# A change to a kernel

A Trainium2 kernel in raw Bass. Each change is traced through the code before it is run; then its result is given, and at the end why.

## The inputs

From the reference program:

~~~python
D_MODEL = 1024
BATCH = 1
SEQ = 512
DEPTH = 2
DEC_BATCH = 8
DEC_SEQ = 4
PAST_LEN = 2048
PAGE_SIZE = 128
N_AB_LAYERS = (DEPTH + 1) // 2
N_C_LAYERS = DEPTH // 2
A_HEADS = 8
A_HEAD_DIM = 64
A_WIDTH = A_HEADS * A_HEAD_DIM
Q_BLOCK = 128
B_WIDTH = D_MODEL // 2
B_CONV = 3
AB_IN_WIDTH = 3 * A_WIDTH + A_HEADS + 3 * B_WIDTH
AB_OUT_WIDTH = A_WIDTH + B_WIDTH
C_HEADS = 8
C_KEY_DIM = 128
C_VAL_DIM = 128
C_QK_WIDTH = C_HEADS * C_KEY_DIM
C_V_WIDTH = C_HEADS * C_VAL_DIM
C_CONV = 4
C_CONV_WIDTH = 2 * C_QK_WIDTH + C_V_WIDTH
C_IN_WIDTH = C_CONV_WIDTH + C_V_WIDTH + 2 * C_HEADS
C_CHUNK = 64
D_FF = 2816
NORM_EPS = 1e-6
DT_MIN = 1e-3
DT_MAX = 1e-1
kernel_name = 'fox_shortconv_gdn_macaron_decode_step'
~~~

The reference program's inputs, by name, type and shape:

~~~text
x_prompt: float32 [1, 512, 1024]
x_sample: float32 [8, 4, 1024]
cache_a_k: float32 [1, 160, 128, 8, 64]
cache_a_v: float32 [1, 160, 128, 8, 64]
cache_a_logf: float32 [1, 160, 128, 8]
page_table: int32 [8, 16]
state_b_conv: float32 [1, 8, 2, 512]
state_c_conv: float32 [1, 8, 3, 3072]
state_c_S: float32 [1, 8, 8, 128, 128]
norm_g: float32 [2, 6, 1024]
ffn_w_gate: float32 [2, 2, 1024, 2816]
ffn_w_up: float32 [2, 2, 1024, 2816]
ffn_w_down: float32 [2, 2, 2816, 1024]
ab_w_in: float32 [1, 1024, 3080]
ab_b_f: float32 [1, 8]
ab_conv_w: float32 [1, 3, 512]
ab_w_out: float32 [1, 1024, 1024]
c_w_in: float32 [1, 1024, 4112]
c_conv_w: float32 [1, 4, 3072]
c_a_log: float32 [1, 8]
c_dt_bias: float32 [1, 8]
c_norm_w: float32 [1, 128]
c_w_out: float32 [1, 1024, 1024]
~~~

## The kernel

This version passes the check below. Parts that the changes do not touch are left out, as marked.

~~~python
from contextlib import ExitStack
import numpy as np
import concourse.bass as bass
from concourse import mybir
from concourse.alu_op_type import AluOpType as ALU
F32 = mybir.dt.float32
F32R = mybir.dt.float32r
I32 = mybir.dt.int32
ACT = mybir.ActivationFunctionType
AX = mybir.AxisListType
P = 128
D_MODEL = 1024
KD = D_MODEL // P
SEQ = 512
DEC_B = 8
DEC_S = 4
NS = DEC_B * DEC_S
T = SEQ + NS
# ... lines 19 to 21 left out
KF = D_FF // P
# ... lines 23 to 27 left out
A_HEADS = 8
A_DIM = 64
A_WIDTH = A_HEADS * A_DIM
NP = A_HEADS // 2
PAGE = 128
PAGES = 2048 // PAGE
B_WIDTH = D_MODEL // 2
B_CONV = 3
MB = B_WIDTH // P
# ... lines 37 to 42 stand in the diff
LEVELS = 7
STAGES = {
    "tensor": (
        (
# ... lines 47 to 76 left out
    "gpsimd": (
# ... lines 78 to 80 left out
        (
            "ab_zeros",
        ),
        (
            "c_constants_ready", "samples_staged",
        ),
    ),
# ... lines 88 to 94 stand in the diff
    with stack:
        sems = {}
        def sem(name):
            if name not in sems:
                sems[name] = stack.enter_context(nc.semaphore(name))
            return sems[name]
        top = [0]
        nth = {}
        for both, even, odd in STAGES.values():
# ... lines 104 to 106 left out
        def reached(name):
            engine = [x for x in STAGES if name in sum(STAGES[x], ())][0]
            passed.append(engine)
            assert passed.count(engine) == nth[name], name
            return 1
        def place(name, shape, dt, at=None):
# ... lines 113 to 119 left out
        xT, _ = place("xT", [P, KD, T], F32)
        hd_hi, at_hd = place("hd_hi", [P, KD, T], F32R)
        hd_lo, _ = place("hd_lo", [P, KD, T], F32R)
        h_hi, at_h = place("h_hi", [P, KF, T], F32R)
        h_lo, _ = place("h_lo", [P, KF, T], F32R)
        raw, _ = place("w_raw", [P, RAW, KU * P], F32)
        w_hi, _ = place("w_hi", [P, 2, KU * P], F32R)
        w_lo, _ = place("w_lo", [P, 2, KU * P], F32R)
        scr, _ = place("scratch", [P, 4, T], F32)
        ident, _ = place("ident", [P, P], F32)
        ones, _ = place("ones", [P, P], F32)
        gains, _ = place("gains", [P, DEPTH * 6 * KD], F32)
        rb, at_rb_free = place("rstd_rows", [P, T], F32)
        small, _ = place("small", [P, 64], F32)
        primer, _ = place("primer", [1, len(PRIMED_SEMS)], F32)
        y_ffn, _ = place("y_ffn", [P, KD, T], F32, at=at_hd)
        y_mix, _ = place("y_mix", [P, KD, T], F32, at=at_h)
        causal, _ = place("causal", [P, P], F32)
        before, _ = place("pages_before", [P, P], F32)
        same_b, _ = place("same_sample", [P, DEC_B], F32)
        new_mask, _ = place("new_key_mask", [NS, NS], F32)
        k_rows_s, at_krs = place("k_rows_sample", [NS, A_WIDTH], F32)
        small2, _ = place("c_small_2", [P, 104], F32)
        proj, _ = place("ab_proj", [P, 24, T], F32, at=at_h)
        at_free = [at_h + 24 * T * 4]
        def ab(name, shape, dt=F32, at=None):
            t, off = place(name, shape, dt, at=at_free[0] if at is None else at)
            if at is None:
                at_free[0] += (int(np.prod(shape[1:])) * 4 + 31) // 32 * 32
            return t, off
        aug_q, _ = ab("aug_q", [P, SEQ])
        aug_k, _ = ab("aug_k", [P, SEQ])
        q_st, at_qst = ab("q_staged", [P, T])
        k_st, at_kst = ab("k_staged", [P, T])
        v_st, at_vst = ab("v_staged", [P, T])
        k_rows, _ = ab("k_rows", [P, PT, P])
        v_rows, _ = ab("v_rows", [P, PT, P])
        probs, at_probs = ab("probs", [P, 2, SEQ])
        probs_t, at_probs_t = ab("probs_turned", [P, 2, SEQ])
        logf_t, _ = ab("logf_by_head", [A_HEADS, T])
        cum, _ = ab("cum_by_head", [A_HEADS, T])
# ... lines 161 to 167 stand in the diff
        b_tail, _ = ab("b_tail", [P, MB, 2 + DEC_B * 2])
        assert at_free[0] <= at_h + 2 * KF * T * 4, at_free
        seg, _ = ab("segment_ones", [A_HEADS, T], at=at_vst)
        pages_f, _ = ab("logf_pages", [P, PAGE, A_HEADS], at=at_probs)
        pages_c, _ = ab("cum_pages", [P, A_HEADS, PAGE], at=at_probs_t)
        b_rows, _ = ab("b_state_rows", [DEC_B * 2, B_WIDTH], at=at_kst)
        bw_rows, _ = ab("b_weight_rows", [B_CONV * MB, P], at=at_qst)
# ... lines 175 to 184 stand in the diff
        b_hist = tiny_ab[:, 8:8 + 64]
        b_w = tiny_ab[:, 72:72 + B_CONV * MB]
        ck_new = tiny_ab[0:NS, 88:96]
# ... lines 188 to 194 left out
        sm_dec = tiny_ab[:, 160:192]
        inv_dec = tiny_ab[:, 192:224]
        s_new = tiny_ab[0:NS, 224:256]
        p_new = tiny_ab[0:NS, 256:288]
        dg_dec = tiny_ab[0:NS, 288:320]
        m_dec = tiny_ab[0:NS, 320:321]
        qkv, _ = place("c_qkv", [P, 24, T], F32, at=at_h)
        z_t, _ = place("c_z", [P, 8, T], F32, at=at_h + 24 * T * 4)
        at_free[0] = at_h + 32 * T * 4
        incl, _ = ab("incl", [P, P])
        later, _ = ab("later", [P, P])
        halves_m, _ = ab("half_masks", [P, LEVELS, P])
        incl_s, _ = ab("incl_sample", [NS, NS])
        same_s, _ = ab("same_sample_tokens", [NS, NS])
        own_s, _ = ab("own_tokens", [NS, DEC_B])
        c_w, _ = ab("c_conv_weights", [P, 96])
        s_all0, at_s0 = ab("states_0", [P, GH, DEC_B, P])
        stage_s, at_stage_s = ab("samples_staged", [P, 24, NS])
        assert at_free[0] <= at_h + 2 * KF * T * 4, at_free[0] - at_h
        hist_rows, _ = ab("c_state_rows", [24, 3072], at=at_s0)
        cw_rows, _ = ab("c_weight_rows", [96, P], at=at_s0 + 12288)
        conv_acc, _ = ab("conv_acc", [P, 2, 3 + SEQ + 7 * DEC_B], at=at_s0)
        tail, _ = ab("c_tail", [P, 24, 27], at=at_s0 + 4608)
        hist, _ = ab("c_history", [P, 24 * 24], at=at_s0 + 12800)
        s_all1, _ = ab("states_1", [P, GH, DEC_B, P], at=at_h)
        s_all = (s_all0, s_all1)
        s_turned, _ = ab("states_turned", [P, GH, DEC_B, P], at=at_h + 16384)
        kd_m, _ = ab("kd_masked", [NS, 2, DEC_B, P], at=at_h + 32768)
        kq_s, _ = ab("kq_sample", [P, 2, GH, NS], at=at_h + 40960)
        s_final, _ = ab("final_states", [P, GH, P], at=at_rb_free)
        tail_rows, _ = ab("tail_rows", [27, 3072], at=at_hd)
# ... lines 226 to 239 left out
        ba_t, _ = ab("ba_by_feature", [P, T], at=at_stage_s)
        c_small, _ = place("c_small", [P, 512], F32, at=at_krs)
# ... lines 242 to 253 left out
        rows_p, _ = place("rows_prompt", [P, PT, D_MODEL], F32, at=at_h)
        rows_s, _ = place("rows_sample", [NS, D_MODEL], F32, at=at_h + PT * D_MODEL * 4)
        gain_rows, _ = place("gain_rows", [DEPTH * 6 * KD, P], F32, at=at_h + (PT + 1) * D_MODEL * 4)
        ps = stack.enter_context(nc.psum_tensor("ps", [P, 8, 512], F32))
# ... lines 258 to 266 left out
        def gemm(name, kind, quads, nk, source, one_first=None):
            order.append(name)
            n0 = gemms[order[-2]]["end"] if len(order) > 1 else 0
            first = n0 + (1 if one_first is not None else 0)
# ... lines 271 to 280 left out
        def plain(w, at=0):
# ... lines 282 to 312 left out
        def sp_gemm(e, g, only=None):
# ... lines 314 to 332 left out
        def act_split(e, n, i, nk):
# ... lines 334 to 338 left out
            e.copy(w_hi[:, n % 2, 0:nk * P], raw[:, n % RAW, 0:nk * P]).then_inc(sem("w_hi_ready"), 1)
# ... lines 340 to 363 left out
        def pe_gate_up(e, g):
            m0 = gate_up_count(g)
            with e.Fori(0, g["quads"]) as i:
                for j in range(4):
                    n = g["first"] + j
                    m = m0 + j // 2
                    if j % 2 == 0 and m >= 2:
                        e.wait_ge(sem("hidden_ready"), PRIMED + i * 2 + (m - 1))
                    elif j % 2 == 0:
                        e.wait_ge(sem("hidden_ready"), PRIMED + i * 2)
                    pe_unit(e, n, i, KD, hd_hi, hd_lo, 0, 4 * (m % 2) + 2 * (j % 2), True, True, None)
        def act_gate_up(e, g):
            m0 = gate_up_count(g)
            e.preload_act_table(ACT.Silu)
            def body(i, last):
                for j in range(4):
                    n = g["first"] + j
                    act_split(e, n + 2, i, nk_of(n + 2 + 4 * (g["quads"] - 1)) if last else KD)
                    if j % 2:
                        m = m0 + j // 2
                        e.wait_ge(sem("unit_done"), i * 4 + (n + 1))
                        e.activation(halves(scr[:, m % 2, :]), cols(4 * (m % 2)), ACT.Silu).then_inc(sem("silu_ready"), 1)
                        e.wait_ge(sem("hidden_ready"), PRIMED + i * 2 + (m + 1))
                        e.copy(h_hi[:, bass.ds(i * 2 + j // 2, 1), :],
                               scr[:, 2 + m % 2:3 + m % 2, :]).then_inc(sem("h_hi_ready"), 1)
# ... lines 389 to 516 left out
        def chain(e, ins):
            count["v"] += 1
            ins.then_inc(sem("vector_small"), 1)
            e.wait_ge(sem("vector_small"), count["v"])
# ... lines 521 to 528 left out
        def dve_norm(e, r):
# ... lines 530 to 535 left out
            e.tensor_scalar(dg[:, SEQ:T], ident[:, P - NS:P], rstd[:, 4:5], None, ALU.mult).then_inc(sem("diag_ready"), 1)
        def act_norm(e, r):
            e.wait_ge(sem("rstd_rows_psum"), r + 1)
            e.copy(halves(rb[:, :]), cols(5)).then_inc(sem("rstd_rows"), 1)
# ... lines 540 to 554 left out
        def act_pre(e, s):
            for k in range(KD):
                e.wait_ge(sem("hd_ready"), s * KD + k + 1)
                e.copy(hd_hi[:, k, :], scr[:, k % 2, :]).then_inc(sem("hd_hi_ready"), 1)
        def dve_post(e, s, l, n, y):
            e.wait_ge(sem("rstd_rows"), 2 * s + 2)
            for k in range(KD):
# ... lines 562 to 565 left out
                e.tensor_tensor(xT[:, k, :], xT[:, k, :], scr[:, k % 2, :], ALU.add).then_inc(sem("x_ready"), 1)
        def act_squares_x(e, s):
            for k in range(KD):
# ... lines 569 to 571 left out
                e.activation(scr[:, 2 + k % 2, :], xT[:, k, :], ACT.Square).then_inc(sem("x_squared"), 1)
# ... lines 573 to 576 left out
        def mark(e, name, ins):
            key = ("mark", name)
            count[key] = count.get(key, 0) + 1
            ins.then_inc(sem(name), 1)
            e.wait_ge(sem(name), count[key])
        def since(e, name, count):
            if not isinstance(count, int) or count > 0:
                e.wait_ge(sem(name), count)
        def pool_ab(e):
            def chained(ins):
                mark(e, "ab_constants", ins)
# ... lines 588 to 593 left out
            view = before[:, :].rearrange("p (b g) -> p b g", g=PAGES)
            select(view, [[-PAGES, DEC_B], [0, PAGES]], 0, 1, 0.0)
            select(view, [[PAGES, DEC_B], [1, PAGES]], -1, -1, 0.0)
            chained(e.memset(same_b[:, :], 1.0))
            select(same_b[:, :], [[-PAGES, DEC_B]], 0, 1, 0.0)
            select(same_b[:, :], [[PAGES, DEC_B]], PAGES - 1, -1, 0.0)
# ... lines 600 to 612 left out
            chained(e.memset(seg[:, :], 1.0))
            chained(e.memset(seg[:, SEQ:T].rearrange("p (b t) -> p b t", t=DEC_S)[:, :, 0:1], 0.0))
            for t in (aug_q, aug_k):
                chained(e.memset(t[:, :], 0.0))
# ... lines 617 to 623 stand in the diff
            e.dma_start(b_f, io["ab_b_f"].rearrange("l h -> h l")).then_inc(sem("ab_small_in"), 16)
            if gemms["ab_qkv"]["n0"]:
                e.wait_ge(sem("unit_done"), gemms["ab_qkv"]["n0"])
# ... lines 627 to 634 left out
            e.dma_start(io["a_logf_prompt"].rearrange("l b (c p) h -> p (l b c) h", p=P),
                        lf_rows[:, 0:PT, :]).then_inc(sem("stored"), 16)
            e.dma_start(io["a_logf_sample"].rearrange("l b t h -> (l b t) h"),
                        lf_rows[0:NS, PT, :]).then_inc(sem("stored"), 16)
            with e.Fori(0, NP) as i:
                e.wait_ge(sem("kv_rows"), i + 1)
                for name, t in (("a_k_prompt", k_rows), ("a_v_prompt", v_rows)):
                    dst = io[name].rearrange("l b (c p) h d -> p (l b c) (h d)", p=P)
                    e.dma_start(dst[:, :, bass.ts(i, P)], t[:, :, :]).then_inc(sem("kv_stored"), 16)
            for name, t in (("a_k_sample", k_rows_s), ("a_v_sample", v_rows_s)):
                e.dma_start(io[name].rearrange("l b t h d -> (l b t) (h d)"), t[:, :]).then_inc(sem("stored"), 16)
            e.wait_ge(sem("vector_stage"), nth["conv_b_done"])
            e.dma_start(io["b_conv_prompt"].rearrange("l b j d -> (l b j) d"), b_out_rows[0:2, :]).then_inc(sem("stored"), 16)
            e.dma_start(io["b_conv_sample"].rearrange("l b j d -> (l b j) d"), b_out_rows[2:2 + 2 * DEC_B, :]
                        ).then_inc(sem("stored"), 16)
# ... lines 650 to 652 left out
            def load_pages(b):
                for g in range(PAGES):
                    page = e.value_load(pt_row[0:1, bass.ds(b * PAGES + g, 1)], min_val=0, max_val=last_page)
                    since(e, "k_page_turned", b * PAGES + (g - KR + 1))
                    e.dma_start(k_page[:, g % KR, :].rearrange("p (o n) -> p o n", o=1),
                                k_cache[:, bass.ds(page, 1), :]).then_inc(sem(f"k_page{g % KR // 2}"), 16)
                for g in range(PAGES):
                    page = e.value_load(pt_row[0:1, bass.ds(b * PAGES + g, 1)], min_val=0, max_val=last_page)
                    since(e, "v_page_used", b * PAGES + (g + 1 - PAGES))
                    e.dma_start(v_page[:, g, :].rearrange("p (o n) -> p o n", o=1),
                                v_cache[:, bass.ds(page, 1), :]).then_inc(sem(f"v_page{g // 4}"), 16)
# ... lines 664 to 667 left out
        def pe_ab(e):
# ... lines 669 to 675 left out
            e.transpose(ps[:, 0, 64:64 + n], bw_rows[:, :], ident[0:n, 0:n]).then_inc(sem("tensor_stage"), reached("conv_b_psum"))
# ... lines 677 to 692 left out
            def scores(i, s):
# ... lines 694 to 697 left out
                else:
                    e.wait_ge(sem("probs_ready"), PRIMED + i * 8 + (s - 1))
# ... lines 700 to 705 left out
            def turn(i, s):
                c = s % PT
                e.wait_ge(sem("probs_normed"), i * 8 + (s + 1))
                if s >= 1:
                    e.wait_ge(sem("probs_turned"), PRIMED + i * 8 + (s - 1))
# ... lines 711 to 713 left out
            def pv(i, s):
                a, c = divmod(s, PT)
                e.wait_ge(sem("probs_turned"), PRIMED + i * 8 + (s + 1))
# ... lines 717 to 721 left out
            with e.Fori(0, NP) as i:
                e.wait_ge(sem("attn_out"), PRIMED + i)
                e.wait_ge(sem("staged"), i + 1)
                for q, t in ((0, k_st), (1, v_st)):
                    for c in range(PT):
                        e.transpose(ps[:, 6 - q, c * P:(c + 1) * P], t[:, c * P:(c + 1) * P], ident[:, :])
                    mm = e.transpose(ps[0:NS, 7, q * P:(q + 1) * P], t[:, SEQ:T], ident[:, :])
# ... lines 729 to 740 left out
            for m in range(MB):
                mm = e.transpose(ps[0:2 + 2 * DEC_B, 0, m * P:(m + 1) * P], b_tail[:, m, :], ident[:, :])
            mm.then_inc(sem("tensor_stage"), reached("b_tail_psum"))
            e.wait_ge(sem("vector_stage"), nth["conv_b_done"])
            e.wait_ge(sem("attn_out"), PRIMED + NP)
            def page_turn(b, g):
                e.wait_ge(sem(f"k_page{g % KR // 2}"), b * 64 + 32 * (g // KR + 1))
                since(e, f"k_turned{g % 2}", b * 8 + g // 2)
# ... lines 749 to 799 stand in the diff
            def lead(e):
                e.copy(halves(scr[:, 0, :])[0:A_HEADS], cols(6)[0:A_HEADS]).then_inc(sem("lead_ready"), 1)
            def out_at(m0):
                def out(e, i, j):
                    e.copy(proj[:, bass.ds(i * 4 + (m0 + j), 1), :].rearrange("p o (h t) -> p (o h) t", h=2),
# ... lines 805 to 810 left out
            e.activation(scr[0:A_HEADS, 1, :], scr[0:A_HEADS, 1, :], ACT.Exp).then_inc(sem("scalar_stage"), reached("gate_exp"))
            e.wait_ge(sem("vector_stage"), nth["gate_exp1"])
            e.activation(scr[0:A_HEADS, 3, :], scr[0:A_HEADS, 2, :], ACT.Ln).then_inc(sem("scalar_stage"), reached("gate_log"))
            e.wait_ge(sem("gpsimd_stage"), nth["ab_zeros"])
            def exp(i, s):
                c = s % PT
                if s >= 1:
                    e.wait_ge(sem("probs_turned_psum"), PRIMED + i * 8 + (s - 1))
# ... lines 819 to 822 left out
            def turned(i, s):
                c = s % PT
                e.wait_ge(sem("probs_turned_psum"), PRIMED + i * 8 + (s + 1))
                if s >= 1:
                    e.wait_ge(sem("pv_done"), PRIMED + i * 8 + (s - 1))
                n = (c + 1) * P
                e.copy(probs_t[:, s % 2, 0:n], ps[:, 2 + s % 2, 0:n]).then_inc(sem("probs_turned"), 1)
            with e.Fori(0, NP) as i:
                e.wait_ge(sem("vector_stage"), nth["b_state_out"])
                e.wait_ge(sem("attn_out"), PRIMED + i)
                e.activation(q_st[:, :], proj[:, bass.ds(i, 1), :].rearrange("p o t -> p (o t)"), ACT.Copy,
                             scale=A_DIM ** -0.5)
                e.copy(v_st[:, :], proj[:, bass.ds(i + 2 * NP, 1), :].rearrange("p o t -> p (o t)"))
                e.copy(k_st[:, :], proj[:, bass.ds(i + NP, 1), :].rearrange("p o t -> p (o t)")).then_inc(sem("staged"), 1)
# ... lines 837 to 839 left out
                    turned(i, s - 1)
                turned(i, 7)
                e.wait_ge(sem("pv_done"), PRIMED + i * 8 + 8)
# ... lines 843 to 860 stand in the diff
                    e.copy(hd_hi[64 * a:64 * a + 64, q, SEQ:T].rearrange("p (b t) -> p b t", t=DEC_S),
                           src[:, q]).then_inc(sem("sample_hi"), 1)
            act_y(e, gemms["ab_out"], y_mix)
        def dve_ab(e):
            dve_proj(e, gemms["ab_qkv"])
            dve_proj(e, gemms["ab_gates"])
            x, t1, t2, t3 = (scr[0:A_HEADS, q, :] for q in range(4))
# ... lines 868 to 877 left out
            chain(e, e.reciprocal(t1, t2))
            chain(e, e.tensor_tensor(t3, t3, t1, ALU.mult))
            chain(e, e.scalar_tensor_tensor(logf_t[:, :], x, 0.0, t3, ALU.min, ALU.subtract))
            e.wait_ge(sem("gpsimd_stage"), nth["ab_zeros"])
# ... lines 882 to 884 left out
            for h in range(A_HEADS):
                ins = e.tensor_tensor_scan(pages_c[:, h, :], ones[:, :], pages_f[:, :, h], 0.0, ALU.mult, ALU.add)
            chain(e, ins)
            e.tensor_copy(page_tot, pages_c[:, :, PAGE - 1]).then_inc(sem("vector_stage"), reached("page_totals"))
# ... lines 889 to 891 left out
            e.tensor_tensor(pages_c[:, :, :], pages_c[:, :, :], page_off.unsqueeze(2).to_broadcast([P, A_HEADS, PAGE]),
# ... lines 893 to 918 left out
            def normalise(i, s):
                c = s % PT
                e.wait_ge(sem("probs_ready"), PRIMED + i * 8 + (s + 1))
                e.reciprocal(row_inv[s % 2], row_sum[s % 2]).then_inc(sem("row_inv"), 1)
# ... lines 923 to 926 left out
            with e.Fori(0, NP) as i:
                e.wait_ge(sem("attn_out"), PRIMED + i)
                for a in range(2):
                    head = ident[0:A_HEADS, bass.ds(i * 2 + a, 1)]
                    e.tensor_scalar(aug_k[64 * a:64 * a + A_HEADS, :], cum[:, 0:SEQ], head, -1.0, ALU.mult, ALU.mult)
# ... lines 932 to 940 stand in the diff
                e.wait_ge(sem("kv_stored"), PRIMED + i * 32)
                e.tensor_copy(k_rows[:, :, :].rearrange("p c n -> p (c n)"), ps[:, 6, :])
                e.tensor_copy(v_rows[:, :, :].rearrange("p c n -> p (c n)"), ps[:, 5, :])
                e.tensor_copy(k_rows_s[:, bass.ts(i, P)], ps[0:NS, 7, 0:P])
                e.tensor_copy(v_rows_s[:, bass.ts(i, P)], ps[0:NS, 7, P:2 * P]).then_inc(sem("kv_rows"), 1)
# ... lines 946 to 950 left out
                e.tensor_tensor(hd_lo[:, bass.ds(i, 1), 0:SEQ].rearrange("p o t -> p (o t)"), ps[:, 4, :],
                                hd_hi[:, bass.ds(i, 1), 0:SEQ].rearrange("p o t -> p (o t)").bitcast(F32),
# ... lines 953 to 955 left out
            flat = scr[:, :, :].rearrange("p a t -> p (a t)")
            ext, acc = flat[:, 0:W + 2], flat[:, 2 * T:2 * T + W]
            e.wait_ge(sem("attn_out"), PRIMED + NP)
            for m in range(MB):
# ... lines 960 to 975 left out
                padded = flat[:, 2 * T + EP:2 * T + EP + DEC_B * ES].rearrange("p (b t) -> p b t", t=ES)[:, :, 0:DEC_S]
                chain(e, e.tensor_tensor(gbs, gbs, padded, ALU.mult))
                chain(e, e.tensor_copy(hd_hi[:, MB + m, :], gb[:, :]))
                chain(e, e.tensor_tensor(hd_lo[:, MB + m, :], gb[:, :], hd_hi[:, MB + m, :].bitcast(F32), ALU.subtract))
# ... lines 980 to 1008 stand in the diff
                e.tensor_tensor(by_head(s_dec[:, :, :]), by_head(s_dec[:, :, :]),
                                cq.unsqueeze(1).to_broadcast([P, PAGES, A_HEADS, DEC_S]), ALU.add).then_inc(sem("scores_out"), 1)
                own(e.tensor_tensor(sn, sn, cq[0:NS], ALU.add))
                own(e.tensor_tensor(sn, sn, new_mask[:, bass.ds(b * DEC_S, DEC_S)].unsqueeze(1).to_broadcast(
                    [NS, A_HEADS, DEC_S]), ALU.add))
# ... lines 1014 to 1020 stand in the diff
                e.wait_ge(sem("max_rows"), b + 1)
                rows_max = ps[:, 4, P:P + NS]
# ... lines 1023 to 1034 stand in the diff
                src = o_dec[64 * a:64 * a + 64, :, :].rearrange("p b (q a t) -> p a q b t", a=2, t=DEC_S)[:, a]
                for q in range(NP):
                    at = (slice(64 * a, 64 * a + 64), q, slice(SEQ, T))
                    ins = e.tensor_tensor(hd_lo[at].rearrange("p (b t) -> p b t", t=DEC_S), src[:, q],
                                          hd_hi[at].bitcast(F32).rearrange("p (b t) -> p b t", t=DEC_S), ALU.subtract)
            ins.then_inc(sem("vector_stage"), reached("mixed_ready"))
            dve_y(e, gemms["ab_out"])
        def pool_c(e):
            def chained(ins):
                mark(e, "c_constants", ins)
# ... lines 1045 to 1073 left out
            e.memset(c_small[:, 500:501], 0.0).then_inc(sem("gpsimd_stage"), reached("c_constants_ready"))
# ... lines 1075 to 1077 left out
            e.tensor_copy(stage_s[:, :, :], qkv[:, :, SEQ:T]).then_inc(sem("gpsimd_stage"), reached("samples_staged"))
# ... lines 1079 to 1089 left out
        def pool_chunk(e, gp, c, it, sfx):
            n = NS if sfx else P
            if not sfx:
                e.wait_ge(sem("tok_psum"), PRIMED + it)
                for x in range(3):
                    src = qkv[:, bass.ds(gp * GH + 2 * GH * x, GH), bass.ds(c * P, P)]
                    ins = e.tensor_copy(stage[:, x, :, :], src)
                ins.then_inc(sem("staged_c"), 1)
# ... lines 1098 to 1107 left out
        def sp_c(e):
# ... lines 1109 to 1114 left out
            e.wait_ge(sem("gpsimd_stage"), nth["c_constants_ready"])
# ... lines 1116 to 1127 left out
            e.wait_ge(sem("gpsimd_stage"), nth["samples_staged"])
            for j in range(GH):
                e.dma_start(s_all[0][:, j], s_in[:, j]).then_inc(sem("states_in0"), 16)
            for gp in range(2):
                e.wait_ge(sem("final_state"), gp + 1)
                e.dma_start(io["c_S_prompt"][0, 0].rearrange("h v k -> v h k")[:, gp * GH:(gp + 1) * GH, :],
                            s_final[:, :, :]).then_inc(sem("final_stored"), 16)
            e.wait_ge(sem("final_stored"), PRIMED + 32)
# ... lines 1136 to 1143 left out
        def pe_c_first(e):
# ... lines 1145 to 1147 left out
            e.transpose(ps[:, 2, 0:96], cw_rows[:, :], ident[0:96, 0:96]).then_inc(sem("tensor_stage"), reached("hist_psum"))
        def pe_chunk(e, gp, it, sfx):
# ... lines 1150 to 1154 left out
            wait("mixed_c", 0)
# ... lines 1156 to 1162 left out
            mm.then_inc(sem("tok_psum"), 1)
# ... lines 1164 to 1259 left out
        def pe_c(e):
# ... lines 1261 to 1265 left out
            e.transpose(ps[0:NS, 1, 0:P], ba_t[:, SEQ:T], ident[:, :]).then_inc(sem("tensor_stage"), reached("ba_psum"))
# ... lines 1267 to 1276 left out
            e.matmul(ps[:, 0, 64:128], ones[0:NS, :], g_own[0:NS, :], start=True, stop=True).then_inc(sem("tensor_stage"), reached("cum_psum"))
            e.wait_ge(sem("vector_stage"), nth["cum_out"])
            e.wait_ge(sem("scalar_stage"), nth["tail_rows"])
            with e.Fori(0, 2) as gp:
                with e.Fori(0, PT) as c:
                    pe_chunk(e, gp, gp * PT + c, "")
                e.wait_ge(sem("mixed_c"), PRIMED + gp * PT + PT)
                for j in range(GH):
                    mm = e.transpose(ps[:, 5, j * P:(j + 1) * P], state[:, j, :], ident[:, :])
                mm.then_inc(sem("final_psum"), 1)
# ... lines 1287 to 1297 left out
        def act_c(e):
            def lead(e):
                e.wait_ge(sem("gpsimd_stage"), nth["c_constants_ready"])
                e.copy(halves(ba_t[:, :]), cols(6)).then_inc(sem("lead_ready"), 1)
            e.preload_act_table(ACT.Silu)
            first = proj_count(gemms["c_qkv"])
# ... lines 1304 to 1329 left out
            e.copy(tail_rows[:, 1536:3072].rearrange("p (x n) -> p x n", x=3), ps[0:27, 5:8, :]).then_inc(sem("scalar_stage"), reached("tail_rows"))
# ... lines 1331 to 1343 left out
            with e.Fori(0, 2) as gp:
                with e.Fori(0, PT) as c:
                    act_chunk(e, gp * PT + c, "")
                e.wait_ge(sem("final_psum"), PRIMED + gp + 1)
                e.wait_ge(sem("final_stored"), PRIMED + gp * 16)
                e.copy(s_final[:, :, :].rearrange("p h k -> p (h k)"), ps[:, 5, :]).then_inc(sem("final_state"), 1)
            for gp in range(2):
                act_chunk(e, gp, "_s")
            e.wait_ge(sem("mixed_c"), PRIMED + 2 * PT + 2)
            for k in range(KD):
                e.copy(hd_hi[:, k, :], z_t[:, k, :]).then_inc(sem("mixed_hi"), 1)
            e.wait_ge(sem("states_stored"), 16 * 8)
            act_y(e, gemms["c_out"], y_mix)
        def act_chunk(e, it, sfx):
# ... lines 1358 to 1362 left out
            wait("tok_psum")
            e.activation(scr[0:n, 0, 0:GH * P], ps[0:n, 2, :], ACT.Square)
            e.activation(scr[0:n, 2, 0:GH * P], ps[0:n, 1, :], ACT.Square).then_inc(sem("sq_ready"), 1)
            e.copy(tok_v[0:n], bank(0, P)).then_inc(sem("v_ready"), 1)
# ... lines 1367 to 1369 left out
            for b, t in ((3, kq_t[:, 0]), (4, kq_t[:, 1]), (5, q_t), (6, kb_t)):
                ins = e.copy(t[:, :, 0:n], ps[:, b, 0:GH * n].rearrange("p (h t) -> p h t", h=GH))
            ins.then_inc(sem("feat_ready"), 1)
            if sfx:
                for j in range(GH):
                    e.wait_ge(sem("states_psum"), it * GH + j + 1)
                    e.copy(s_turned[:, j, 0:4, :].rearrange("p b v -> p (b v)"), ps[:, 4 + 2 * (j % 2), :]).then_inc(sem("turned_a"), 1)
                e.wait_ge(sem("kq_psum"), it + 1)
                e.copy(kq_s[:, :, :, :].rearrange("p x j t -> p (x j t)"), ps[:, 0, 0:2 * GH * NS]).then_inc(sem("kq_ready"), 1)
            wait("x0_psum")
            e.copy(x_m[0:n, :, 0:n], bank(2, n)).then_inc(sem("x0_ready"), 1)
            for l in range(1, levels_of(sfx)):
                for hf in range(2):
                    wait("t1_psum", 2 * (l - 1) + hf + 1, 2 * per)
                    e.copy(t1[0:n, 2 * hf:2 * hf + 2, 0:n], bank(2 + hf, n)[:, 2 * hf:2 * hf + 2]).then_inc(sem("t1_ready"), 1)
            wait("u_psum")
            e.copy(u_vec[0:n], bank(1, P)).then_inc(sem("u_ready"), 1)
            wait("o_psum")
            e.activation(scr[0:n, 0, 0:GH * P], ps[0:n, 2, :], ACT.Square).then_inc(sem("osq_ready"), 1)
# ... lines 1389 to 1392 left out
        def dve_c(e):
            def conv(e, i, j):
# ... lines 1395 to 1398 left out
                def own(ins):
                    step[0] += 1
                    ins.then_inc(sem("conv_step"), 1)
                    e.wait_ge(sem("conv_step"), i * 20 + j * 5 + step[0])
                e.wait_ge(sem("proj_ready"), first + i * 4 + (j + 1))
# ... lines 1404 to 1412 left out
                if j >= 2:
                    e.tensor_copy(small[:, 34 + j:35 + j], acc[:, 0:1]).then_inc(sem("ext_free"), 1)
                e.tensor_copy(small[:, 40 + j:41 + j], acc[:, 1:2]).then_inc(sem("conv_acc"), 1)
            first = proj_count(gemms["c_qkv"])
# ... lines 1417 to 1459 left out
            e.tensor_copy(small[:, 50:51], n_G[:, 0:1]).then_inc(sem("vector_stage"), reached("cum_out"))
            with e.Fori(0, 2) as gp:
                e.wait_ge(sem("final_psum"), PRIMED + gp)
# ... lines 1463 to 1472 left out
        def dve_chunk(e, gp, c, it, sfx):
# ... lines 1474 to 1477 left out
            def own(ins):
                step[0] += 1
                ins.then_inc(sem("chunk_step"), 1)
# ... lines 1481 to 1524 left out
            e.tensor_tensor(xt, mask_of(ident[0:n, 0:n]), xt, ALU.subtract).then_inc(sem("xt1_ready"), 1)
# ... lines 1526 to 1533 left out
            for j in range(GH):
                ng = n_G[0:n, bass.ds(c * 8 + gp * GH + j, 1)]
                ins = e.scalar_tensor_tensor(b_mat[0:n, j, :], bank(kr, P)[:, j], ng, tok_v[0:n, j, :], ALU.mult, ALU.add)
            ins.then_inc(sem("b_ready"), 1)
# ... lines 1538 to 1562 left out
            if not sfx:
                wait("dr_psum")
                for j in range(GH):
                    gl = e_last[:, bass.ds(c * 8 + gp * GH + j, 1)]
                    ins = e.scalar_tensor_tensor(state[:, j, :], state[:, j, :], gl, ps[:, 3, j * P:(j + 1) * P],
                                                 ALU.mult, ALU.add)
                ins.then_inc(sem("state_ready"), 1)
# ... lines 1570 to 1574 left out
            e.memset(small[:, 61:62], 0.0).then_inc(sem("mixed_c"), 1)
        def new_states(e, it, j, gp):
            e.wait_ge(sem("ds_psum"), it * GH + j + 1)
            for b in range(DEC_B):
                gl = e_last_s[:, b * 8 + gp * GH + j:b * 8 + gp * GH + j + 1]
                ins = e.scalar_tensor_tensor(s_all[it][:, j, b, :], s_all[it][:, j, b, :], gl,
                                             ps[:, 6 + b // 4, (b % 4) * P:(b % 4 + 1) * P], ALU.mult, ALU.add)
            ins.then_inc(sem("state_step"), 1)
# ... lines 1583 to 1600 left out
            e.wait_ge(sem("rows_out"), PT * 2 + 1)
            e.dma_start(io["y_prompt"].rearrange("b (c p) d -> p (b c) d", p=P), rows_p[:, :, :]).then_inc(sem("stored"), 16)
            e.dma_start(io["y_sample"].rearrange("b t d -> (b t) d"), rows_s[:, :]).then_inc(sem("stored"), 16)
            e.wait_ge(sem("stored"), 16 * (2 + 6 * any(x[0] == "ab" for x in subs)))
            if ("ab", 0, 0) in subs:
                e.wait_ge(sem("kv_stored"), PRIMED + 2 * 16 * NP)
# ... lines 1607 to 1610 left out
            e.memset(ident[:, :], 0.0).then_inc(sem("gpsimd_stage"), reached("ident_zero"))
            e.memset(ones[:, :], 1.0).then_inc(sem("gpsimd_stage"), reached("ones_ready"))
            e.wait_ge(sem("gpsimd_stage"), nth["ident_zero"])
            e.affine_select(out=ident[:, :], in_=ident[:, :], compare_op=ALU.not_equal, fill=1.0, base=0,
                            pattern=[[-1, P]], channel_multiplier=1).then_inc(sem("gpsimd_stage"), reached("ident_ready"))
# ... lines 1616 to 1621 left out
            e.wait_ge(sem("gpsimd_stage"), nth["ident_ready"])
            e.wait_ge(sem("gpsimd_stage"), nth["ones_ready"])
# ... lines 1624 to 1655 left out
                        e.wait_ge(sem("rows_out"), u - 3)
# ... lines 1657 to 1684 left out
        def _(e):
            e.wait_ge(sem("tensor_stage"), nth["gains_psum"])
            chain(e, e.tensor_copy(gains[:, :], ps[:, 7, 0:DEPTH * 6 * KD]))
            for l in range(DEPTH):
                for n in (1, 5):
                    at = (l * 6 + n) * KD
                    ins = e.tensor_scalar(gains[:, at:at + KD], gains[:, at:at + KD], 0.5, None, ALU.mult)
# ... lines 1692 to 1717 left out
                    e.tensor_copy(rows_p[:, c, 4 * q * P:4 * (q + 1) * P], ps[:, u % 4, :]).then_inc(sem("rows_out"), 1)
            e.wait_ge(sem("rows_psum"), 2 * PT + 1)
            e.tensor_copy(rows_s[:, :].rearrange("p (a n) -> p a n", a=2), ps[0:NS, 4:6, :]).then_inc(sem("rows_out"), 1)
# ... lines 1721 to 1753 left out
~~~

## The check

Each version is built for the chip and then run in the instruction-level simulator with its race detector on. The run must end, and the outputs must be finite and agree with the reference within bounds. A version can fail by a data race, a semaphore race, a deadlock, NaN or inf, wrong values, a read of memory that it has not written, or a refusal by the build. The simulator fills memory that was never written with NaN and refuses most reads of bytes that still belong to an earlier tile. The race detector takes semaphore waits and drains, with what follows from them, as order. Queue order serves between TensorE's matmuls and transposes, except in the row-tile case below; on another engine it does not order a compute instruction's write after an earlier compute instruction's read, whatever the distance. It also counts as data races, when nothing orders them, two engines on one PSUM bank and 32-partition quadrant, reads included; two matmuls from different row tiles of one tiling mode into one bank and quadrant; and two Pool instructions in which different Q7 cores both read or both write the same 16 partitions, the cores being counted from each operand's start partition. A wait on an engine's compute instruction covers its earlier compute instructions. Most reads of SBUF or PSUM bytes last written under another tensor's name are refused, padding included.

## Change 1, to the kernel above

~~~diff
--- before.py
+++ after.py
@@ -37,6 +37,7 @@
 NEG = -1e30
 TINY = 1e-15
 KR = 8
+GP = 4
 C_HEADS = 8
 C_CONV = 4
 GH = 4
@@ -88,7 +89,7 @@
 }
 PRIMED = 1
 PRIMED_SEMS = ("hidden_ready", "attn_out", "probs_ready", "probs_turned", "probs_turned_psum", "pv_done", "kv_stored",
-               "tok_psum", "mixed_c", "final_stored", "final_psum")
+               "o_decode_ready", "tok_psum", "mixed_c", "final_stored", "final_psum")
 SUBLAYERS = [("ffn", 0, 0), ("ab", 0, 0), ("ffn", 0, 1), ("ffn", 1, 0), ("c", 1, 0), ("ffn", 1, 1)]
 def build(nc, io, subs=SUBLAYERS):
     stack = ExitStack()
@@ -161,7 +162,7 @@
         ck_past, _ = ab("cum_past", [P, A_HEADS, P])
         v_rows_s, _ = ab("v_rows_sample", [NS, A_WIDTH])
         k_new, _ = ab("k_new", [P, NP, NS])
-        q_dec, _ = ab("q_decode", [P, NP, DEC_B, 2, DEC_S])
+        q_dec, _ = ab("q_decode", [P, NP, NS])
         cq_rows, _ = ab("cum_query_rows", [P, A_HEADS, NS])
         o_dec, _ = ab("o_decode", [P, DEC_B, NS])
         lf_rows, _ = ab("logf_rows", [P, PT + 1, A_HEADS])
@@ -175,10 +176,15 @@
         b_out_rows, _ = ab("b_out_rows", [2 + DEC_B * 2, B_WIDTH], at=at_kst)
         k_page, _ = ab("k_pages", [P, KR, A_WIDTH], at=at_h)
         v_page, _ = ab("v_pages", [P, PAGES, A_WIDTH], at=at_h + KR * A_WIDTH * 4)
-        k_turned, _ = ab("k_turned", [P, 2, A_WIDTH], at=at_probs)
+        k_turned, _ = ab("k_turned", [P, 2, NP, GP * PAGE], at=at_h + (KR + PAGES) * A_WIDTH * 4)
+        s_rows, _ = ab("s_rows", [NS, 2, GP * PAGE], at=at_probs)
+        assert at_h + (KR + PAGES + 2 * GP) * A_WIDTH * 4 <= at_probs
         s_dec, _ = ab("s_decode", [P, PAGES, NS], at=at_probs_t)
         p_dec, _ = ab("p_decode", [P, PAGES, NS], at=at_probs_t + PAGES * NS * 4)
         pt_row, _ = place("page_row", [1, DEC_B * PAGES], I32)
+        q_now = scr[:, 2, 0:160]
+        q_diag = q_now.rearrange("p (q x) -> p q x", x=NS + 8)
+        o_rows = scr[0:NS, 3, 0:A_WIDTH]
         tiny_ab, _ = place("ab_small", [P, 8 * NS + 128], F32)
         pt_col = tiny_ab[:, 0:1].bitcast(I32)
         b_f = tiny_ab[0:A_HEADS, 1:2]
@@ -617,7 +623,7 @@
             for a in range(2):
                 chained(e.memset(aug_q[64 * a:64 * a + A_HEADS, :], 1.0))
                 chained(e.memset(aug_k[64 * a + 32:64 * a + 32 + A_HEADS, :], 1.0))
-            e.memset(q_dec[:, :, :, :, :], 0.0).then_inc(sem("gpsimd_stage"), reached("ab_zeros"))
+            e.memset(small[:, 63:64], 0.0).then_inc(sem("gpsimd_stage"), reached("ab_zeros"))
         def sp_ab(e):
             e.dma_start(pt_row[:, :], io["page_table"].rearrange("(o b) g -> o (b g)", o=1)).then_inc(sem("pages_in"), 16)
             e.dma_start(pt_col, io["page_table"].rearrange("b (g o) -> (b g) o", o=1)).then_inc(sem("pages_in"), 16)
@@ -749,51 +755,77 @@
                 for q in range(NP):
                     mm = e.transpose(ps[:, g % 2, q * P:(q + 1) * P], k_page[:, g % KR, q * P:(q + 1) * P], ident[:, :])
                 mm.then_inc(sem("k_page_turned"), 1)
-            def page_scores(b, g):
-                e.wait_ge(sem(f"k_turned{g % 2}"), b * 8 + (g // 2 + 1))
+            def group_scores(b, G):
+                for x in range(2):
+                    e.wait_ge(sem(f"k_turned{x}"), b * 8 + (G * 2 + 2))
+                if G == 0:
+                    e.wait_ge(sem("q_now_ready"), b + 1)
+                since(e, "s_rows_ready", b * 4 + G)
+                if G == 1:
+                    since(e, "scores_out", b)
                 for q in range(NP):
-                    mm = e.matmul(ps[:, 2, g * NS + q * 8:g * NS + q * 8 + 8], k_turned[:, g % 2, q * P:(q + 1) * P],
-                                  q_dec[:, q, bass.ds(b, 1), :, :].rearrange("p o a t -> p (o a t)"), start=True, stop=True)
-                mm.then_inc(sem("page_scored"), 1)
-            def all_scores(b):
-                page_turn(b, 0)
-                since(e, "scores_out", b)
-                for g in range(1, PAGES):
-                    page_turn(b, g)
-                    page_scores(b, g - 1)
-                page_scores(b, PAGES - 1)
+                    mm = e.matmul(ps[0:NS, 2 + 4 * (G % 2), :], q_now[:, q * NS:(q + 1) * NS], k_turned[:, G % 2, q, :],
+                                  start=q == 0, stop=q == NP - 1)
+                mm.then_inc(sem("group_scored"), 1)
+            def group_turn(b, G):
+                for x in range(GP):
+                    at = (G * GP + x) * NS
+                    mm = e.transpose(ps[:, 7, at:at + NS], s_rows[:, G % 2, x * PAGE:(x + 1) * PAGE], ident[0:NS, 0:NS])
+                mm.then_inc(sem("group_turned"), 1)
+            def all_scores(b, first=False):
+                for G in range(PAGES // GP):
+                    for x in range(GP):
+                        page_turn(b, G * GP + x)
+                    if G >= 1:
+                        group_scores(b, G - 1)
+                    if G >= 2:
+                        group_turn(b, G - 2)
+                group_scores(b, 3)
+                group_turn(b, 2)
+                e.wait_ge(sem("s_rows_ready"), b * 4 + 4)
+                if first:
+                    e.wait_ge(sem("o_decode_ready"), PRIMED)
+                else:
+                    e.wait_ge(sem("o_decode_ready"), PRIMED + b - 1)
                 for q in range(NP):
-                    mm = e.matmul(ps[0:NS, 3, q * 8:q * 8 + 8], k_new[:, q, :],
-                                  q_dec[:, q, bass.ds(b, 1), :, :].rearrange("p o a t -> p (o a t)"), start=True, stop=True)
-                mm.then_inc(sem("scores_decode"), 1)
-            def maxima(b):
+                    mm = e.matmul(ps[0:NS, 3, q * 8:q * 8 + 8], k_new[:, q, :], q_now[:, q * 40:q * 40 + 8],
+                                  start=True, stop=True)
+                mm.then_inc(sem("new_scored"), 1)
+                group_turn(b, 3)
+            def maxima(b, first=False):
                 e.wait_ge(sem("max_ready"), b + 1)
                 e.transpose(ps[0:NS, 4, 0:P], mx_dec, ident[:, :]).then_inc(sem("max_turned"), 1)
                 e.wait_ge(sem("max_diag"), b + 1)
+                if not first:
+                    e.wait_ge(sem("o_rows_ready"), b)
                 e.matmul(ps[:, 4, P:P + NS], ones[0:NS, :], dg_dec, start=True, stop=True).then_inc(sem("max_rows"), 1)
-            def weighted_values(b):
+            def weighted_values(b, last=False):
                 e.wait_ge(sem("p_decode"), b + 1)
-                since(e, "o_decode_ready", b)
+                e.wait_ge(sem("o_decode_ready"), PRIMED + b)
                 for g in range(PAGES):
                     if g % 4 == 0:
                         e.wait_ge(sem(f"v_page{g // 4}"), b * 64 + 64)
-                    for q in range(NP):
-                        mm = e.matmul(ps[:, 5, q * 8:q * 8 + 8], v_page[:, g, q * P:(q + 1) * P],
-                                      p_dec[:, g, q * 8:q * 8 + 8], start=g == 0 and q == 0, stop=False,
-                                      skip_group_check=True)
-                    mm.then_inc(sem("v_page_used"), 1)
+                    e.matmul(ps[0:NS, 5, :], p_dec[:, g, :], v_page[:, g, :], start=g == 0, stop=False
+                             ).then_inc(sem("v_page_used"), 1)
+                e.matmul(ps[0:NS, 5, :], p_new, v_rows_s[:, :], start=False, stop=True)
+                e.wait_ge(sem("sums_ready"), b + 1)
+                e.wait_ge(sem("scores_out"), DEC_B if last else b + 2)
+                e.matmul(ps[0:NS, 3, 200:201], sm_dec, ones[:, 0:1], start=True, stop=True).then_inc(sem("pv_decode"), 1)
+            def turn_output(b):
                 for q in range(NP):
-                    e.matmul(ps[:, 5, q * 8:q * 8 + 8], v_rows_s[:, q * P:(q + 1) * P], p_new[:, q * 8:q * 8 + 8],
-                             start=False, stop=q == NP - 1, skip_group_check=True)
-                e.wait_ge(sem("sums_ready"), b + 1)
-                e.matmul(ps[:, 6, 0:NS], ones[:, :], sm_dec, start=True, stop=True).then_inc(sem("pv_decode"), 1)
-            all_scores(0)
-            maxima(0)
+                    mm = e.transpose(ps[:, 3, 256 + q * NS:256 + (q + 1) * NS], o_rows[:, q * P:(q + 1) * P],
+                                     ident[0:NS, 0:NS])
+                mm.then_inc(sem("o_turned"), 1)
+            all_scores(0, True)
+            maxima(0, True)
             with e.Fori(1, DEC_B) as b:
                 all_scores(b)
                 weighted_values(b - 1)
                 maxima(b)
-            weighted_values(DEC_B - 1)
+                turn_output(b - 1)
+            weighted_values(DEC_B - 1, True)
+            e.wait_ge(sem("o_rows_ready"), DEC_B)
+            turn_output(DEC_B - 1)
             e.wait_ge(sem("vector_stage"), nth["mixed_ready"])
             pe_y(e, gemms["ab_out"], 0)
         def act_ab(e):
@@ -843,18 +875,29 @@
                 e.copy(hd_hi[:, bass.ds(i, 1), 0:SEQ].rearrange("p o t -> p (o t)"), ps[:, 4, :]).then_inc(sem("attn_hi"), 1)
             e.wait_ge(sem("tensor_stage"), nth["b_tail_psum"])
             e.copy(b_out_rows[:, :], ps[0:2 + 2 * DEC_B, 0, :]).then_inc(sem("scalar_stage"), reached("b_tail_out"))
+            e.wait_ge(sem("stored"), 16 * 6)
+            e.wait_ge(sem("kv_stored"), PRIMED + 2 * 16 * NP)
             def exp_scores(b):
-                for g in range(0, PAGES, 2):
-                    e.wait_ge(sem("k_page_turned"), b * PAGES + (g + 1))
-                    since(e, "page_scored", b * PAGES + max(g - 1, 0))
-                    e.copy(k_turned[:, 0, :], ps[:, 0, :]).then_inc(sem("k_turned0"), 1)
+                def rows_out(G):
+                    e.wait_ge(sem("group_scored"), b * 4 + (G + 1))
+                    since(e, "group_turned", b * 4 + (G - 1))
+                    e.copy(s_rows[:, G % 2, :], ps[0:NS, 2 + 4 * (G % 2), :]).then_inc(sem("s_rows_ready"), 1)
+                for G in range(PAGES // GP):
+                    since(e, "group_scored", b * 4 + (G - 1))
+                    for g in (4 * G, 4 * G + 2):
+                        e.wait_ge(sem("k_page_turned"), b * PAGES + (g + 1))
+                        e.copy(k_turned[:, G % 2, :, (g % GP) * PAGE:(g % GP + 1) * PAGE],
+                               ps[:, 0, :].rearrange("p (q n) -> p q n", n=PAGE)).then_inc(sem("k_turned0"), 1)
+                    if G >= 1:
+                        rows_out(G - 1)
+                rows_out(3)
                 e.wait_ge(sem("shifted"), b + 1)
                 e.activation(p_new, s_new, ACT.Exp)
                 e.activation(p_dec[:, :, :], s_dec[:, :, :], ACT.Exp).then_inc(sem("p_decode"), 1)
             exp_scores(0)
             with e.Fori(1, DEC_B) as b:
                 exp_scores(b)
-            e.wait_ge(sem("o_decode_ready"), DEC_B)
+            e.wait_ge(sem("o_decode_ready"), PRIMED + DEC_B)
             for a in range(2):
                 src = o_dec[64 * a:64 * a + 64, :, :].rearrange("p b (q a t) -> p a q b t", a=2, t=DEC_S)[:, a]
                 for q in range(NP):
@@ -932,9 +975,7 @@
                     ins = e.tensor_scalar(aug_q[64 * a + 32:64 * a + 32 + A_HEADS, :], cum[:, 0:SEQ], head, None, ALU.mult)
                 ins.then_inc(sem("aug_ready"), 1)
                 e.wait_ge(sem("staged"), i + 1)
-                for a in range(2):
-                    e.tensor_copy(q_dec[64 * a:64 * a + 64, bass.ds(i, 1), :, a, :].rearrange("p o b t -> p (o b) t"),
-                                  q_st[64 * a:64 * a + 64, SEQ:T].rearrange("p (b t) -> p b t", t=DEC_S))
+                e.tensor_copy(q_dec[:, bass.ds(i, 1), :].rearrange("p o t -> p (o t)"), q_st[:, SEQ:T])
                 e.tensor_copy(k_new[:, bass.ds(i, 1), :].rearrange("p o t -> p (o t)"), k_st[:, SEQ:T])
                 row_maxima(i, 0)
                 e.wait_ge(sem("kv_rows_psum"), i + 1)
@@ -980,29 +1021,50 @@
             e.tensor_copy(small[:, 32:33], b_tail[:, 0, 0:1]).then_inc(sem("vector_stage"), reached("b_tail_ready"))
             e.wait_ge(sem("scalar_stage"), nth["b_tail_out"])
             e.tensor_copy(small[:, 33:34], hd_hi[:, MB, 0:1].bitcast(F32)).then_inc(sem("vector_stage"), reached("conv_b_done"))
+            flat = scr[:, :, :].rearrange("p a t -> p (a t)")
+            e.wait_ge(sem("stored"), 16 * 6)
+            e.wait_ge(sem("kv_stored"), PRIMED + 2 * 16 * NP)
+            chain(e, e.memset(q_now[:, :], 0.0))
+            def output_rows(b):
+                e.wait_ge(sem("pv_decode"), b + 1)
+                e.reciprocal(inv_dec[0:NS, 0:1], ps[0:NS, 3, 200:201]).then_inc(sem("inv_ready"), 1)
+                e.wait_ge(sem("inv_ready"), b + 1)
+                e.tensor_scalar(o_rows[:, :], ps[0:NS, 5, :], inv_dec[0:NS, 0:1], None, ALU.mult).then_inc(sem("o_rows_ready"), 1)
             def output(b):
-                e.wait_ge(sem("pv_decode"), b + 1)
-                e.reciprocal(inv_dec, ps[:, 6, 0:NS]).then_inc(sem("inv_ready"), 1)
-                e.wait_ge(sem("inv_ready"), b + 1)
-                e.tensor_tensor(o_dec[:, bass.ds(b, 1), :].rearrange("p o n -> p (o n)"), ps[:, 5, 0:NS], inv_dec,
-                                ALU.mult).then_inc(sem("o_decode_ready"), 1)
+                e.wait_ge(sem("o_turned"), b + 1)
+                for a in range(2):
+                    at = slice(64 * a, 64 * a + 64)
+                    ins = e.tensor_copy(
+                        o_dec[at, bass.ds(b, 1), :].rearrange("p o (q a t) -> p (o q) a t", a=2, t=DEC_S)[:, :, a],
+                        ps[at, 3, 256:256 + 160].rearrange("p (q x) -> p q x", x=40)[:, :, a * DEC_S:(a + 1) * DEC_S])
+                ins.then_inc(sem("o_decode_ready"), 1)
             def softmax(b, first=False):
-                for g in range(1, PAGES, 2):
-                    e.wait_ge(sem("k_page_turned"), b * PAGES + (g + 1))
-                    since(e, "page_scored", b * PAGES + (g - 1))
-                    e.tensor_copy(k_turned[:, 1, :], ps[:, 1, :]).then_inc(sem("k_turned1"), 1)
+                since(e, "new_scored", b)
+                for a in range(2):
+                    at = slice(64 * a, 64 * a + 64)
+                    e.tensor_copy(q_diag[at, :, a * DEC_S:(a + 1) * DEC_S], q_dec[at, :, bass.ds(b * DEC_S, DEC_S)]
+                                  ).then_inc(sem("q_half"), 1)
+                e.wait_ge(sem("q_half"), b * 2 + 2)
+                e.tensor_copy(small[:, 30:31], q_now[:, 0:1]).then_inc(sem("q_now_ready"), 1)
+                for G in range(PAGES // GP):
+                    since(e, "group_scored", b * 4 + (G - 1))
+                    for g in (4 * G + 1, 4 * G + 3):
+                        e.wait_ge(sem("k_page_turned"), b * PAGES + (g + 1))
+                        e.tensor_copy(k_turned[:, G % 2, :, (g % GP) * PAGE:(g % GP + 1) * PAGE],
+                                      ps[:, 1, :].rearrange("p (q n) -> p q n", n=PAGE)).then_inc(sem("k_turned1"), 1)
                 step = [0]
                 per = 6
                 def own(ins):
                     step[0] += 1
                     ins.then_inc(sem("decode_step"), 1)
                     e.wait_ge(sem("decode_step"), b * per + step[0])
-                e.wait_ge(sem("scores_decode"), b + 1)
+                e.wait_ge(sem("new_scored"), b + 1)
+                e.wait_ge(sem("group_turned"), b * 4 + 4)
                 by_head = lambda t: t.rearrange("p g (h t) -> p g h t", t=DEC_S)
                 ck = ck_past[:, :, bass.ds(b * PAGES, PAGES)].rearrange("p h g -> p g h")
                 cq = cq_rows[:, :, bass.ds(b * DEC_S, DEC_S)]
                 sn = s_new.rearrange("p (h t) -> p h t", t=DEC_S)
-                e.tensor_tensor(by_head(s_dec[:, :, :]), by_head(ps[:, 2, :].rearrange("p (g n) -> p g n", n=NS)),
+                e.tensor_tensor(by_head(s_dec[:, :, :]), by_head(ps[:, 7, :].rearrange("p (g n) -> p g n", n=NS)),
                                 ck.unsqueeze(3).to_broadcast([P, PAGES, A_HEADS, DEC_S]), ALU.subtract)
                 own(e.tensor_tensor(sn, ps[0:NS, 3, 0:NS].rearrange("p (h t) -> p h t", t=DEC_S),
                                     ck_new.unsqueeze(2).to_broadcast([NS, A_HEADS, DEC_S]), ALU.subtract))
@@ -1014,7 +1076,7 @@
                 own(e.tensor_reduce(mx_dec, s_dec[:, :, :].rearrange("p g n -> p n g"), AX.X, ALU.max))
                 e.tensor_tensor(mx_dec[0:NS], mx_dec[0:NS], s_new, ALU.max).then_inc(sem("max_ready"), 1)
                 if not first:
-                    output(b - 1)
+                    output_rows(b - 1)
                 e.wait_ge(sem("max_turned"), b + 1)
                 own(e.tensor_reduce(m_dec, ps[0:NS, 4, 0:P], AX.X, ALU.max))
                 e.tensor_scalar(dg_dec, ident[0:NS, 0:NS], m_dec, None, ALU.mult).then_inc(sem("max_diag"), 1)
@@ -1023,12 +1085,15 @@
                 e.tensor_tensor(s_new, s_new, rows_max[0:NS], ALU.subtract)
                 e.tensor_tensor(s_dec[:, :, :], s_dec[:, :, :], rows_max.unsqueeze(1).to_broadcast([P, PAGES, NS]),
                                 ALU.subtract).then_inc(sem("shifted"), 1)
+                if not first:
+                    output(b - 1)
                 e.wait_ge(sem("p_decode"), b + 1)
                 own(e.tensor_reduce(sm_dec, p_dec[:, :, :].rearrange("p g n -> p n g"), AX.X, ALU.add))
                 e.tensor_tensor(sm_dec[0:NS], sm_dec[0:NS], p_new, ALU.add).then_inc(sem("sums_ready"), 1)
             softmax(0, True)
             with e.Fori(1, DEC_B) as b:
                 softmax(b)
+            output_rows(DEC_B - 1)
             output(DEC_B - 1)
             e.wait_ge(sem("sample_hi"), 8)
             for a in range(2):
~~~

### Trace

1. Hunks in order.
- `GP = 4` is new, and `PRIMED_SEMS` gains `o_decode_ready`.
- `q_dec` shrinks from 256 to 128 floats.
- `k_turned` becomes `[P, 2, NP, 512]` at `at_h + 49152`. `s_rows` goes over `probs`. `q_now`, `q_diag` and `o_rows` live in `scr` rows 2 and 3.
- The Pool zeroing of `q_dec` becomes a memset of `small[:, 63:64]`.
- PE: `group_scores` uses banks 2 and 6, `group_turn` bank 7, new-key scores, sums and turned output bank 3, values bank 5.
- ACT: waits on `stored` and `kv_stored`, writes half of `k_turned`, and evacuates `s_rows`.
- DVE: the same two waits, the `q_now` zeroing and diagonal, odd pages, and `output` split in two.

2. Space. After `proj` (24*544*4 = 52224): `aug_q` to 54272, `aug_k` to 56320, `q_st` to 58496, `k_st` to 60672, `v_st` to 62848, `k_rows` to 64896, `v_rows` to 66944 = `at_probs`. `k_turned` spans 49152 to 65536, so the new assert holds (65536 <= 66944). `s_rows` takes 2*512*4 = 4096 bytes, as `probs` does. Later tiles only move down by 512 bytes.

3. Does `k_turned` overwrite live bytes? It covers the tail of `proj`, the augmented and staged rows, `b_out_rows` (at `k_st`), `k_rows` and the start of `v_rows`. Both writers wait `stored >= 16 * 6` (two logf, two sample rows, two conv stores: six) and `kv_stored >= PRIMED + 128` (4 trips of 2 DMAs). The last stores are issued after Pool's wait on `conv_b_done`, which covers DVE's conv reads of `proj`; that chain also passes ACT's `b_tail_out` and PE's `b_tail_psum`, so earlier PE reads are done. Ordered.

4. Query layout. `q_diag` puts (q, a, t) at column q*40 + a*4 + t. The window `q*NS:(q+1)*NS` sees it at q*8 + a*4 + t; for q = 3 the window 96..128 holds 120..128 only. Everything else is zero from `e.memset(q_now[:, :], 0.0)`, closed by `chain`. Four accumulating matmuls thus give 32 rows by 512 keys, 2 KiB, one bank. The new-key operand `q*40:q*40+8` gives the same order. `q_dec` needs no zeroing, because each of four trips writes all 32 columns.

5. Reuse of `q_now`. Softmax b waits `new_scored >= b`, the last PE read of trip b-1. PE waits `q_now_ready >= b + 1`, which follows `q_half >= 2b + 2`. At b = 0 the first wait is rightly absent, since the memset was waited for.

6. Group pipeline at b = 0. PE turns pages 0..7; page 6 needs `k_turned0 >= 3`, given by ACT's copy of page 4 before `rows_out(0)`. `group_scores(0)` needs both counts at 2. Pages 8..11: page 10 needs 5, so ACT must pass `rows_out(0)`, which needs `group_scored >= 1`, already emitted. `group_scores(1)` waits `s_rows_ready >= 1`, then `group_turn(0)` reads it. `rows_out(2)` needs `group_turned >= 1`, emitted at the end of PE's G = 2. The tail `group_scores(3)` waits 3 and `group_turn(3)` follows the wait for 4. No cycle appears.

7. Could `k_turned` half 0 be rewritten early across trips? At b = 1, G = 0 the wait is `group_scored >= 3`, meaning groups 0..2 of trip 0, the last user of half 0 being group 2. At G = 1 it is 4, covering group 3. `rows_out` has the matching `group_turned` counts, 3 and 4. A middle trip, b = 4, gives 15 and 16.

8. Bank 7. DVE reads it in the first `s_dec` subtract; `scores_out` is on a later DVE instruction. PE's first overwrite in trip b, `group_turn(b, 0)`, comes after `group_scores(b, 1)`, which waits `scores_out >= b`. DVE reads after `group_turned >= 4b + 4`; 16 transposes fill all 512 columns.

9. Bank 3 has three uses.
- New scores of b overwrite after `o_decode_ready >= PRIMED + b - 1`, meaning `output(b-2)` is done; trip 1 asks only for the priming. `turn_output(b-1)` comes later on PE.
- The sums matmul waits `scores_out >= b + 2`, so softmax b+1 has read its new scores; the last call asks 8.
- `turn_output(b-1)` follows the wait `o_rows_ready >= b` in `maxima(b)`, so column 200 and bank 5 have been read.
- Cleared written-bits in the bank leave data alone, by the Trainium skill's PSUM page, and each matmul there starts its own group.

10. Does the split output deadlock? PE trip b: scores, values b-1, maxima b, turn b-1. DVE: max_ready, `output_rows(b-1)` (needs `pv_decode >= b`), max_diag, shifted, `output(b-1)` (needs `o_turned >= b`). Values b-1 need `scores_out >= b + 1`, raised before `max_ready`, and `o_decode_ready >= PRIMED + b - 1`, raised in softmax b-1. PE then reaches the turn without waiting for `output(b-1)`. In the last trip, `output_rows(7)` precedes PE's wait for 8 and `turn_output(7)`. Consistent.

11. Values. `p_dec[:, g, :]` as weights gives (h,t) rows by 512 features in bank 5, started only at g = 0 and ended by `p_new`. Rewriting is held by `o_decode_ready >= PRIMED + b`. The transposed columns are 256 + q*32 + n; the wanted n = q*8 + a*4 + t lands at 256 + q*40 + a*4 + t, exactly the read. The largest is 383, inside the 128 written columns.

12. DVE write-after-read. `inv_dec` and `o_rows` for b are rewritten after `output(b-1)` waited on `o_turned`, whose PE chain includes `o_rows_ready`. `p_dec` is rewritten by ACT after `shifted`, which follows `pv_decode`; DVE's own sum was waited through `own`.

13. Row 2 of `scr` earlier held conv accumulators; their last uses end in `chain`. Row 3 is likewise past. Both keep the name `scr`. Operands are legal: PSUM enters only PE, ACT and DVE instructions, one PSUM input each.

14. Pool writes `small[:, 63:64]` and DVE `small[:, 30:31]`. Shown uses of `small` are columns 32, 33, 34+j, 40+j, 50 and 61; other uses and the priming code are left out and cannot be judged. Net six more semaphores; the total is not shown.

15. No fault follows from the printed lines. The forecast is that the version passes; the residual risk lies in unseen uses of `small`.

Verdict before the run: it passes the check (chance of passing: 83 in 100).

### Result

The version passed the check.

## Why change 1 passed

A near version failed with a data race:

~~~text
PsumBankConflict: PSUM bank conflict (core 0): DVE READ(ps) and the earlier PE WRITE(ps) both use PSUM bank 4, partitions 0-31, and nothing orders them: the earlier instruction is PE instruction #5046 and engine DVE is only synchronized with PE instructions through #5045.
Prior Instruction I-4497 :  PE Matmult wait:S[max_ready]>=R[PE_tmp_4339] out=[dt.float32@ps_set+2048:[[4096, 32], [1, 128]]] in=[dt.float32@ident_58_set:[[128, 128], [1, 128]], dt.float32@ab_small_105_set+128:[[384, 128], [1, 32]]] start_tensor_calc=True stop_tensor_calc=True is_transpose=True tile_size=(128, 32) tile_position=(0, 0)  update:S[max_turned]++1
[cut]
~~~

From that version to this one (the hunks that bear on the fault; 5 others are left out):

~~~diff
--- before.py
+++ after.py
@@ -784,4 +783,9 @@
                 group_scores(b, 3)
                 group_turn(b, 2)
+                e.wait_ge(sem("s_rows_ready"), b * 4 + 4)
+                if first:
+                    e.wait_ge(sem("o_decode_ready"), PRIMED)
+                else:
+                    e.wait_ge(sem("o_decode_ready"), PRIMED + b - 1)
                 for q in range(NP):
                     mm = e.matmul(ps[0:NS, 3, q * 8:q * 8 + 8], k_new[:, q, :], q_now[:, q * 40:q * 40 + 8],
@@ -789,12 +793,14 @@
                 mm.then_inc(sem("new_scored"), 1)
                 group_turn(b, 3)
-            def maxima(b):
+            def maxima(b, first=False):
                 e.wait_ge(sem("max_ready"), b + 1)
                 e.transpose(ps[0:NS, 4, 0:P], mx_dec, ident[:, :]).then_inc(sem("max_turned"), 1)
                 e.wait_ge(sem("max_diag"), b + 1)
+                if not first:
+                    e.wait_ge(sem("o_rows_ready"), b)
                 e.matmul(ps[:, 4, P:P + NS], ones[0:NS, :], dg_dec, start=True, stop=True).then_inc(sem("max_rows"), 1)
-            def weighted_values(b):
+            def weighted_values(b, last=False):
                 e.wait_ge(sem("p_decode"), b + 1)
-                since(e, "o_decode_ready", b)
+                e.wait_ge(sem("o_decode_ready"), PRIMED + b)
                 for g in range(PAGES):
                     if g % 4 == 0:
@@ -804,13 +810,13 @@
                 e.matmul(ps[0:NS, 5, :], p_new, v_rows_s[:, :], start=False, stop=True)
                 e.wait_ge(sem("sums_ready"), b + 1)
-                e.matmul(ps[0:NS, 4, 200:201], sm_dec, ones[:, 0:1], start=True, stop=True).then_inc(sem("pv_decode"), 1)
+                e.wait_ge(sem("scores_out"), DEC_B if last else b + 2)
+                e.matmul(ps[0:NS, 3, 200:201], sm_dec, ones[:, 0:1], start=True, stop=True).then_inc(sem("pv_decode"), 1)
             def turn_output(b):
-                e.wait_ge(sem("o_rows_ready"), b + 1)
                 for q in range(NP):
-                    mm = e.transpose(ps[:, 4, 256 + q * NS:256 + (q + 1) * NS], o_rows[:, q * P:(q + 1) * P],
+                    mm = e.transpose(ps[:, 3, 256 + q * NS:256 + (q + 1) * NS], o_rows[:, q * P:(q + 1) * P],
                                      ident[0:NS, 0:NS])
                 mm.then_inc(sem("o_turned"), 1)
-            all_scores(0)
-            maxima(0)
+            all_scores(0, True)
+            maxima(0, True)
             with e.Fori(1, DEC_B) as b:
                 all_scores(b)
@@ -1021,5 +1028,5 @@
             def output_rows(b):
                 e.wait_ge(sem("pv_decode"), b + 1)
-                e.reciprocal(inv_dec[0:NS, 0:1], ps[0:NS, 4, 200:201]).then_inc(sem("inv_ready"), 1)
+                e.reciprocal(inv_dec[0:NS, 0:1], ps[0:NS, 3, 200:201]).then_inc(sem("inv_ready"), 1)
                 e.wait_ge(sem("inv_ready"), b + 1)
                 e.tensor_scalar(o_rows[:, :], ps[0:NS, 5, :], inv_dec[0:NS, 0:1], None, ALU.mult).then_inc(sem("o_rows_ready"), 1)
@@ -1030,5 +1037,5 @@
                     ins = e.tensor_copy(
                         o_dec[at, bass.ds(b, 1), :].rearrange("p o (q a t) -> p (o q) a t", a=2, t=DEC_S)[:, :, a],
-                        ps[at, 4, 256:256 + 160].rearrange("p (q x) -> p q x", x=40)[:, :, a * DEC_S:(a + 1) * DEC_S])
+                        ps[at, 3, 256:256 + 160].rearrange("p (q x) -> p q x", x=40)[:, :, a * DEC_S:(a + 1) * DEC_S])
                 ins.then_inc(sem("o_decode_ready"), 1)
             def softmax(b, first=False):
~~~

The easiest place to break is the softmax-sum read. DVE raises `max_ready` and then runs `output_rows(b - 1)`. At that point PE is free to issue `e.transpose(ps[0:NS, 4, 0:P], mx_dec, ...)`.

The near version kept the sums in bank 4 (`ps[0:NS, 4, 200:201]`). Its message names that transpose, PE #5046, against a DVE read of bank 4. DVE was synchronized only through #5045, likely the sums matmul behind `pv_decode`. The DVE side is then likely the `reciprocal`; the message does not print it. Columns 200 and 0 to 127 are disjoint, but the rule is per bank and quadrant, reads included. It comes from the message and the skill's PSUM page.

Here sums and turned output sit in bank 3, so the read shares no bank with that transpose.
- The sums matmul waits `scores_out` at `DEC_B if last else b + 2`, after DVE has read the new scores.
- `turn_output(b - 1)` follows `e.wait_ge(sem("o_rows_ready"), b)` in `maxima(b)`, after the reciprocal.
- New scores of b + 1 wait `PRIMED + b`, after `output(b - 1)`.

The run shows no race. Removing any one of these waits alone is not run.

On a chip. No chip run of this version is shown, and a pass in the simulator leaves that open.

The trace in hindsight. The forecast was right. Step 9 decided it: its three bank 3 orderings recount correctly, and they guard the data moved out of bank 4. Step 3 names the wrong engine: the stores and the wait on `conv_b_done` stand in `sp_ab`, not in Pool's code; the order it draws from them still holds. Bank 4 itself was never traced: its remaining order is `max_ready`, `max_turned`, `max_diag`, `max_rows`. Step 13 on earlier `scr` uses rests partly on left-out lines, as does step 14 on `small` and the semaphore total; its net six recounts as eight new names less `page_scored` and `scores_decode`. The passing run settles both doubts for the checker.

To carry over. When small results are placed in free columns of a PSUM bank, list every other engine's access to that bank and quadrant, and find a wait between each pair, even for disjoint columns. Pay most attention to reads issued just after the increment that releases the other engine.
